# A change to a kernel

A Trainium2 kernel in raw Bass. Each change is traced through the code before it is run; then its result is given, and at the end why.

## The inputs

From the reference program:

~~~python
D_MODEL = 1024
BATCH = 1
SEQ = 1024
DEPTH = 2
DEC_BATCH = 8
DEC_SEQ = 8
PAST_LEN = 2048
PAGE_SIZE = 128
CONV_DIM = D_MODEL // 4
CONV_GROUPS = 4
CONV_W = 3
HG_WIDTH = D_MODEL // 4
HG_HEADS = 4
HG_DK = HG_WIDTH // HG_HEADS
HG_DV = HG_WIDTH // HG_HEADS
HG_CHUNK = 64
ATT_WIDTH = D_MODEL // 2
HEAD_DIM = 64
N_HEADS = ATT_WIDTH // HEAD_DIM
N_KV = 4
KV_WIDTH = N_KV * HEAD_DIM
IDX_HEADS = 8
IDX_DIM = 32
TOPK_MAX = 256
Q_BLOCK = 128
MIX_WIDTH = CONV_DIM + HG_WIDTH + ATT_WIDTH
N_MEM = 256
X_HEADS = 4
X_HEAD_DIM = 128
X_WIDTH = X_HEADS * X_HEAD_DIM
D_FF = 4 * D_MODEL
ROPE_THETA = 10000.0
LN_EPS = 1e-5
DN_ALPHA = (2 * DEPTH) ** 0.25
DN_BETA = (8 * DEPTH) ** -0.25
SPLIT_SIZES = (CONV_DIM, CONV_DIM, CONV_DIM, HG_WIDTH, HG_WIDTH, HG_WIDTH, HG_WIDTH,
               ATT_WIDTH, KV_WIDTH, KV_WIDTH, IDX_HEADS * IDX_DIM, IDX_DIM, IDX_HEADS)
SPLIT_POINTS = tuple(int(s) for s in np.cumsum(SPLIT_SIZES)[:-1])
N_IN = sum(SPLIT_SIZES)
F32 = jnp.float32
~~~

The reference program's inputs, by name, type and shape:

~~~text
x_prompt: float32 [1, 1024, 1024]
x_sample: float32 [8, 8, 1024]
cache_k: float32 [2, 160, 128, 4, 64]
cache_v: float32 [2, 160, 128, 4, 64]
cache_kidx: float32 [2, 160, 128, 32]
state_hgrn: float32 [2, 8, 4, 64, 64]
state_conv: float32 [2, 8, 2, 256]
cache_mem_k: float32 [2, 8, 256, 4, 128]
cache_mem_v: float32 [2, 8, 256, 4, 128]
page_table: int32 [8, 16]
mem_prompt: float32 [1, 256, 1024]
w_in: float32 [2, 1024, 3112]
w_conv: float32 [2, 3, 256]
hg_lb_logits: float32 [2, 256]
hg_norm: float32 [2, 256]
w_out: float32 [2, 1024, 1024]
ln1_g: float32 [2, 1024]
ln1_b: float32 [2, 1024]
w_xq: float32 [2, 1024, 512]
w_xk: float32 [2, 1024, 512]
w_xv: float32 [2, 1024, 512]
w_xo: float32 [2, 512, 1024]
ln2_g: float32 [2, 1024]
ln2_b: float32 [2, 1024]
w_up: float32 [2, 1024, 4096]
w_down: float32 [2, 4096, 1024]
ln3_g: float32 [2, 1024]
ln3_b: float32 [2, 1024]
~~~

## The kernel

This version passes the check below. Parts that the changes do not touch are left out, as marked.

~~~python
from contextlib import ExitStack, contextmanager
import concourse.bass as bass
from concourse import mybir
F32 = mybir.dt.float32
F32R = mybir.dt.float32r
BF16 = mybir.dt.bfloat16
U8 = mybir.dt.uint8
I32 = mybir.dt.int32
ALU = mybir.AluOpType
ACT = mybir.ActivationFunctionType
AX = mybir.AxisListType.X
P = 128
D = 1024
DEPTH = 2
SEQ = 1024
DB, DT = 8, 8
NS = DB * DT
TOK = SEQ + NS
NT = SEQ // P + 1
# ... lines 20 to 24 left out
HD, NKV, NH = 64, 4, 8
# ... lines 26 to 34 left out
EPS = 1e-5
# ... lines 36 to 39 left out
LEVELS = [64, 32, 16, 8, 4, 2, 1]
# ... lines 41 to 61 left out
        self.eng, self.sem, self.n = eng, sem, 0
    def mark(self, ins):
        self.n += 1
        ins.then_inc(self.sem, 1)
    def wait(self):
        self.eng.wait_ge(self.sem, self.n)
# ... lines 68 to 70 left out
def rows(t):
    return P if t < NT - 1 else NS
def build(nc, i, o):
    ctx = ExitStack()
    with ctx:
# ... lines 76 to 84 left out
        kvrow = ctx.enter_context(nc.sbuf_tensor("kv_rows", [P, DB * NPG], I32))
        ps = ctx.enter_context(nc.psum_tensor("ps", [P, 8 * 512], F32))
        sems, stacks, rest = [], [ctx], {}
        s_kit = ctx.enter_context(nc.semaphore("cached_kidx"))
        s_kvp = [ctx.enter_context(nc.semaphore(f"kv_gathered{n}")) for n in range(3)]
        def sem(name):
            s = stacks[-1].enter_context(nc.semaphore(name))
            sems.append(s)
            return s
        def at(region, off, *dims):
            n = 1
            for x in dims:
                n *= x
            base = (OFF[region] if isinstance(region, str) else region) + off
            if base < NHEAD:
                v = ar[:, base:base + n]
            else:
                v = rest["f32"][:, base - NHEAD:base - NHEAD + n]
            if len(dims) == 2:
                v = v.rearrange("p (a b) -> p a b", a=dims[0])
            if len(dims) == 3:
                v = v.rearrange("p (a b c) -> p a b c", a=dims[0], b=dims[1])
            if len(dims) == 4:
                v = v.rearrange("p (a b c d) -> p a b c d", a=dims[0], b=dims[1], c=dims[2])
            return v
        def cs(name):
            return cst[:, CST[name][0]:CST[name][1]]
        def bank(n, w=512):
            return ps[:, n * 512:n * 512 + w]
        def tcol(t):
            return slice(t * P, t * P + rows(t))
# ... lines 116 to 121 left out
        lb, oml = small[:, 4:6], small[:, 6:8]
        eps_t = small[:, 8:9]
# ... lines 124 to 151 left out
                dve.tensor_copy(cst16[:, :], at("A", 0, NCST16)).then_inc(s_cn, 1)
                dve.wait_ge(s_cn, 17)
                dve.tensor_copy(cst16[NS:P, 128 + TOK:], at("A", 0, NCST16)[0:NS, 128 + TOK:])
                dve.tensor_copy(msk[:, :], at("A", NCST16, NMASK))
# ... lines 156 to 216 left out
        with nc.Block() as block:
            @block.sync
            def _(sp):
                X = at("X", 0, NT, D)
# ... lines 221 to 232 left out
def topk(e, dve, ch):
    S, M = e["at"]("S", 0, SOFF + SW), e["at"]("M", 0, 2304 + SW)
# ... lines 235 to 266 left out
    def mark():
        count(ALU.is_gt)
        ch(dve.tensor_scalar(miss, cnt, -1.0, float(TOPK), ALU.mult, ALU.add))
        ch(dve.tensor_scalar(miss, miss, BIG, None, ALU.mult))
        for i, (off, w, moff) in enumerate(sel):
            x, u, t16 = S[:, off:off + w], M16[:, moff:moff + w], tie[:, 0:w]
            ch.mark(dve.tensor_scalar(u, x, thr[:, i:i + 1], BIG, ALU.is_lt, ALU.mult))
            ch(dve.tensor_scalar(t16, x, thr[:, i:i + 1], BIG, ALU.is_equal, ALU.mult))
            ch(dve.tensor_tensor_scan(x, t16, t16, 0.0, ALU.add, ALU.max))
            if i == n - 1:
                ch(dve.tensor_copy(other[NS:P, 0:1], x[0:NS, w - 1:w]))
                ch(dve.tensor_tensor(miss[NS:P, i:i + 1], miss[NS:P, i:i + 1], other[NS:P, 0:1], ALU.subtract))
            ch(dve.scalar_tensor_tensor(t16, x, miss[:, i:i + 1], t16, ALU.is_gt, ALU.mult))
            ch(dve.tensor_tensor(u, u, t16, ALU.max))
    return find, mark
def for_pages(eng, e, first, load, until=None):
# ... lines 283 to 306 left out
def index_block(e):
    nc, i, o, at, bank, tcol, sem, layer = (e[k] for k in ("nc", "i", "o", "at", "bank", "tcol", "sem", "layer"))
    ident, w_idx, ps = e["ident"], e["w_idx"], e["ps"]
    X = at("X", 0, NT, D)
# ... lines 311 to 313 left out
    QKI = at("C", 0, 3, TOK)
# ... lines 315 to 324 left out
    S = at("S", 0, SOFF + SW)
# ... lines 326 to 341 left out
    with nc.Block() as block:
# ... lines 343 to 361 left out
        def _(pe):
# ... lines 363 to 427 left out
            def sample_score(n):
# ... lines 429 to 434 left out
                for rr_ in range(2):
                    part = slice(64 * rr_, 64 * rr_ + 64)
# ... lines 437 to 510 left out
        def _(dve):
# ... lines 512 to 517 left out
            ch(dve.tensor_copy(e["lb"], e["lb_tab"][:, bass.ds(layer, 1), :].rearrange("p l c -> p (l c)")))
            ch(dve.tensor_scalar(e["oml"], e["lb"], -1.0, 1.0, ALU.mult, ALU.add))
# ... lines 520 to 522 left out
            def add(n):
# ... lines 524 to 575 left out
            for pb in range(4):
                for hq in range(4):
                    dst = QB[32 * pb:32 * pb + 32].rearrange("p g (i x y q) -> p g i x y q", i=2, x=2, y=4)
                    src = QKI[32 * hq:32 * hq + 32, 0:2, SEQ:TOK].rearrange("p x (g b q) -> p g x b q", g=2, b=4)
# ... lines 580 to 588 left out
HG_GROUPS = [(0, 3), (3, 6), (6, 9)]
def second(x, m):
    if not m:
        return x
    if len(x.shape) == 2:
        return x.rearrange("p (n a m) -> p n a m", a=2, m=m)[:, :, 1, :]
    return x.rearrange("p c (n a m) -> p c n a m", a=2, m=m)[:, :, :, 1, :]
def mixer_block(e):
    nc, i, o, at, bank, tcol, sem, layer = (e[k] for k in ("nc", "i", "o", "at", "bank", "tcol", "sem", "layer"))
    ident, par, ps = e["ident"], e["par"], e["ps"]
# ... lines 599 to 604 left out
    CH, CB, CC, GQ = (at("C", n * 2 * TOK, 2, TOK) for n in range(4))
    GF, GG = CH, CC
    nU = 2 * (SEQ + 2)
    UP = at("U", 0, 2, SEQ + 2)
    US = at("U", nU, 2, DB, DT + 2)
    GI = at("G", 0, NT, 256)
    w0 = par[:, 0:6].rearrange("p (j c) -> p j c", j=3)
    hgn = par[:, 6:8]
    cst0 = par[:, 8:8 + 4 * DB].rearrange("p (c b j) -> p c b j", c=2, b=DB)
    s_wl = e["s_wl"]
    s_fp, s_fe, s_up, s_ue, s_rp, s_re, s_rot = (sem(n) for n in (
        "feat_done", "feat_copied", "tok_done", "tok_copied", "rot_turned", "rot_copied", "rotated"))
    s_krd = [sem(f"k_rows_out{n}") for n in range(2)]
# ... lines 618 to 643 stand in the diff
        for gg, (ta, tb) in enumerate(HG_GROUPS):
            for nn in range(8):
                for t in range(ta, tb):
# ... lines 647 to 652 stand in the diff
            for n, (c0, w) in enumerate(WBLK):
                if n >= 2:
                    if n == 2:
                        sp.wait_ge(s_fp, 4)
                    if n == 3:
                        sp.wait_ge(s_fp, 8)
                    if n == 4:
                        sp.wait_ge(s_up, NT)
                    if n == 5:
                        sp.wait_ge(s_up, 2 * NT)
# ... lines 663 to 676 left out
            sp.wait_ge(s_cv, 1)
# ... lines 678 to 696 left out
        def _(pe):
# ... lines 698 to 714 left out
            def turn(n, t, chunks):
# ... lines 716 to 747 left out
            na = 0
            def heads_att(t, lhs, rhs, c0, m):
                nonlocal na
                R = rows(t)
                if na >= 2:
                    pe.wait_ge(s_ad, na - 1)
# ... lines 754 to 797 stand in the diff
                    for h in range(4):
                        c, hh = h // 2, h % 2
                        ins = pe.matmul(bank(7)[64 * hh:64 * hh + 64, c * HD:(c + 1) * HD],
                                        KHT[:, t % 2, h * HD:(h + 1) * HD], GI[:, t, h * HD:(h + 1) * HD],
# ... lines 802 to 824 stand in the diff
                        if n:
# ... lines 826 to 844 stand in the diff
            dst = [CH, CB, CC, GQ, GF, GG]
            nf = [0]
            def feat():
                f = nf[0]
                nf[0] += 1
                act.wait_ge(s_fp, f + 1)
                if f == 8:
                    act.wait_ge(s_cu, 1)
                act.copy(dst[f // 2][:, f % 2, :], ps[:, (f % 2) * 1536:(f % 2) * 1536 + TOK]).then_inc(s_fe, 1)
            def turned(n, t, chunks):
                act.wait_ge(s_rp, n + 1)
                src = bank(n % 2, chunks * P).rearrange("p (c s) -> p c s", c=chunks)[:, :, 0:rows(t)]
                if chunks == 2:
                    act.copy(kT[:, :, tcol(t)], src).then_inc(s_re, 1)
                else:
                    act.mul(qT[:, :, tcol(t)], src, -(HD ** -0.5)).then_inc(s_re, 1)
            for _ in range(8):
                feat()
            for n in range(2):
                for t in range(NT):
                    u, R = NT * n + t, rows(t)
                    act.wait_ge(s_up, u + 1)
                    if u >= 2:
                        act.wait_ge(s_rot, u - 1)
                    if n == 0:
                        act.copy(V[0:R, t, :], bank(6 + u % 2)[0:R, 256:512])
                        act.copy(zk[0:R, u % 2, 0:256], bank(6 + u % 2)[0:R, 0:256]).then_inc(s_ue, 1)
                    else:
                        act.copy(zk[0:R, u % 2, :], bank(6 + u % 2)[0:R, :]).then_inc(s_ue, 1)
                    if t >= 2:
                        turned(NT * n + t - 2, t - 2, 2 + 2 * n)
                for t in (NT - 2, NT - 1):
                    turned(NT * n + t, t, 2 + 2 * n)
# ... lines 878 to 880 left out
            act.activation(GF, GF, ACT.Sigmoid).then_inc(s_sg, 1)
            for t in range(NT):
                u, R = 2 * NT + t, rows(t)
                act.wait_ge(s_up, u + 1)
# ... lines 885 to 928 stand in the diff
            ch = chains(e, pool, "pool")
            ch.mark(pool.memset(UP[:, :, 0:2], 0.0))
# ... lines 931 to 933 left out
            for c in range(2):
                ch.mark(pool.tensor_tensor(UP[:, c, 2:], CH[:, c, 0:SEQ], CC[:, c, 0:SEQ], ALU.mult))
                ins = pool.tensor_tensor(US[:, c, :, 2:], CH[:, c, SEQ:TOK].rearrange("p (b s) -> p b s", b=DB),
                                         CC[:, c, SEQ:TOK].rearrange("p (b s) -> p b s", b=DB), ALU.mult)
                ch(ins)
            pool.engine_nop().then_inc(s_cu, 1)
            def rotate(n, t, w):
# ... lines 941 to 961 left out
                else:
# ... lines 963 to 975 left out
                    pool.engine_nop().then_inc(s_rot, 1)
# ... lines 977 to 980 left out
            for c in range(2):
                for part in range(3):
                    a = 512 * part
                    if part < 2:
                        dst, src, n = CB[:, c, a:a + 512], lambda j: UP[:, c, a + j:a + j + 512], 512
                    else:
                        dst, src, n = (CB[:, c, SEQ:TOK].rearrange("p (b s) -> p b s", b=DB),
# ... lines 988 to 991 left out
                    ch(pool.tensor_scalar(a0, src(0), w0[:, 0, c:c + 1], None, ALU.mult))
                    ch(pool.tensor_scalar(a1, src(1), w0[:, 1, c:c + 1], None, ALU.mult))
                    ch(pool.tensor_tensor(a0, a0, a1, ALU.add))
                    ch(pool.tensor_scalar(a1, src(2), w0[:, 2, c:c + 1], None, ALU.mult))
                    ch(pool.tensor_tensor(a0, a0, a1, ALU.add))
                    ch(pool.tensor_tensor(dst, dst, a0, ALU.mult))
            pool.engine_nop().then_inc(s_cv, 1)
# ... lines 999 to 1063 stand in the diff
            ch = chains(e, dve, "dve")
            find, mark = topk(e, dve, ch)
            ch.mark(dve.tensor_scalar(e["krow"], e["krow"], float(NPHYS * ID), None, ALU.add))
            find()
            mark()
            ch.mark(dve.tensor_scalar(M16[:, 0:P], e["causal"], -1.0, None, ALU.mult))
# ... lines 1070 to 1082 stand in the diff
                    ch.mark(dve.tensor_tensor(KH[:, c, v].rearrange("p (n m) -> p n m", m=m),
# ... lines 1084 to 1154 stand in the diff
    ident, ident16 = e["ident"], e["ident16"]
    qT, kT, V = at("X", 0, 4, TOK), at("X", 4 * TOK, 2, TOK), at("X", 6 * TOK, NT, 256)
    YT = at("A", 0, KC, TOK)
    M16 = at("M", 0, 2304 + SW).bitcast(BF16)
    KV = [[at(*x, NPG // 2, 512) for x in half] for half in (
        (("W", 0), ("W", 4096)), (("C", 0), ("C", 4096)), (("X", 0), ("S", 0)))]
    Pb, PT = at("S", 0, 3, 2, SEQ), at("G", 0, 4, 512)
# ... lines 1162 to 1169 left out
    for n, (t, c) in enumerate(units):
        W = (t + 1) * P
# ... lines 1172 to 1182 left out
    s_kp = e["s_kvp"]
# ... lines 1184 to 1195 left out
    with nc.Block() as block:
# ... lines 1197 to 1214 left out
        def _(pe):
            def scores(ci):
# ... lines 1217 to 1220 left out
                for hh in range(2):
                    part = slice(64 * hh, 64 * hh + 64)
# ... lines 1223 to 1225 left out
            def turn(q):
# ... lines 1227 to 1233 left out
            def values(q):
                n, tiles = groups[q]
                t, c = units[n]
                pe.wait_ge(s_ga, q + 1)
                if c == 0 and t >= 2 and q == groups_of[n][0]:
                    pe.wait_ge(s_ye, t - 1)
                for k, (j, hh) in enumerate(tiles):
                    kv = 2 * (c // 2) + hh
                    ins = pe.matmul(bank(6 + t % 2)[64 * hh:64 * hh + 64, c * P:(c + 1) * P],
                                    V[:, j, kv * HD:(kv + 1) * HD], PT[:, q % 4, k * P:(k + 1) * P],
                                    start=(j == 0), stop=(j == t), skip_group_check=True)
                ins.then_inc(s_pv, 1)
# ... lines 1246 to 1337 left out
        def _(act):
            def exp(n, hh):
                t, c = units[n]
                W = (t + 1) * P
# ... lines 1342 to 1472 left out
        sem = e["sem"]
        self.in_, self.var, self.root, self.unit, self.ready = (
            sem(name + x) for x in ("_params", "_var", "_root", "_unit", "_ready"))
        self.st = e["stat"][:, 40:64].rearrange("p (a b) -> p a b", a=2)
# ... lines 1477 to 1482 left out
        R, k = rows(t), t % 2
# ... lines 1484 to 1491 left out
        R, k = rows(t), t % 2
# ... lines 1493 to 1497 left out
        R, k = rows(t), t % 2
# ... lines 1499 to 1507 left out
        R = rows(t)
# ... lines 1509 to 1514 left out
def out_block(e):
    nc, i, o, at, bank, tcol, sem, layer = (e[k] for k in ("nc", "i", "o", "at", "bank", "tcol", "sem", "layer"))
    ident, ps = e["ident"], e["ps"]
    X, YT = at("X", 0, NT, D), at("A", 0, KC, TOK)
# ... lines 1519 to 1527 left out
    s_op, s_oa, s_ht, s_he = (sem(n) for n in ("out_done", "out_added", "h_turned", "h_copied"))
# ... lines 1529 to 1637 left out
def cross_block(e):
    nc, i, o, at, bank, tcol, sem, layer = (e[k] for k in ("nc", "i", "o", "at", "bank", "tcol", "sem", "layer"))
    ident, ps = e["ident"], e["ps"]
    X, HT = at("X", 0, NT, D), at("A", 0, KC, TOK)
# ... lines 1642 to 1654 left out
    s_sk, s_sv = [sem(f"mem_keys{n}") for n in range(4)], [sem(f"mem_values{n}") for n in range(4)]
    s_qp, s_qe, s_qm = (sem(n) for n in ("xq_done", "xq_copied", "xq_masked"))
    s_sp, s_sb, s_mx, s_ex, s_pn, s_tp, s_te, s_pv, s_pe, s_xp, s_xa, s_ht, s_he, s_vb = (sem(n) for n in (
        "xs_done", "xs_batch", "xs_max", "xs_exp", "xp_scaled", "xp_turned", "xp_copied", "xo_done", "xo_copied",
        "xproj_done", "xproj_added", "h2_turned", "h2_copied", "xv_batch"))
# ... lines 1660 to 1729 left out
            def values(t):
                pe.wait_ge(s_te, t + 1)
                if t:
                    pe.wait_ge(s_pe, t)
                if t < NT - 1:
                    for h in range(XH):
                        for a in range(2):
                            ins = pe.matmul(bank(4)[:, h * P:(h + 1) * P], MV[:, a, h * P:(h + 1) * P],
                                            PT[:, 2 * h + a, :], start=(a == 0), stop=(a == 1))
                    ins.then_inc(s_pv, 1)
                else:
                    for b in range(DB):
                        pe.wait_ge(s_sv[b % 4], 16 * (b // 4 + 1))
                        for h in range(XH):
                            for a in range(2):
                                ins = pe.matmul(bank(4)[:, h * P + b * DT:h * P + (b + 1) * DT],
                                                SV[b % 4][:, a, h * P:(h + 1) * P],
                                                PT[:, 2 * h + a, b * DT:(b + 1) * DT], start=(a == 0), stop=(a == 1))
                        ins.then_inc(s_vb, 1)
# ... lines 1749 to 1871 left out
    nc, i, o, at, bank, tcol, sem, layer = (e[k] for k in ("nc", "i", "o", "at", "bank", "tcol", "sem", "layer"))
    ps = e["ps"]
# ... lines 1874 to 1887 left out
    s_ub, s_rl, s_sq, s_qh, s_ql, s_dn, s_ad = (sem(n) for n in (
        "up_halves", "up_relu", "u_squared", "u_high", "u_low", "down_done", "down_added"))
# ... lines 1890 to 2131 left out
    ins = {k: nc.dram_tensor("in_" + k, v.shape, mybir.dt.from_np(v.dtype), kind="ExternalInput").ap()
           for k, v in arrays.items()}
# ... lines 2134 to 2144 left out
~~~

## The check

Each version is built for the chip and then run in the instruction-level simulator with its race detector on. The run must end, and the outputs must be finite and agree with the reference within bounds. A version can fail by a data race, a semaphore race, a deadlock, NaN or inf, wrong values, a read of memory that it has not written, or a refusal by the build. The simulator fills memory that was never written with NaN and refuses most reads of bytes that still belong to an earlier tile.

## Change 1, to the kernel above

~~~diff
--- before.py
+++ after.py
@@ -618,26 +618,31 @@
     s_qs, s_kd, s_tk = sem("hg_qk_scaled"), sem("hg_end_diff"), sem("topk_tiles_done")
     s_cu, s_cv, s_co = (sem(n) for n in ("conv_u", "conv_done", "mix_out"))
     s_hin, s_oa = sem("hg_state_in"), sem("hg_sample_att_o")
-    s_sg, s_lf, s_kk, s_b, s_D, s_E, s_G = (sem(n) for n in (
-        "hg_sigmoid", "hg_logf", "hg_gate", "hg_cumsum", "hg_diff", "hg_exp", "hg_level"))
+    s_sg, s_lf, s_kk, s_b, s_E, s_G = (sem(n) for n in (
+        "hg_sigmoid", "hg_logf", "hg_gate", "hg_cumsum", "hg_exp", "hg_level"))
+    s_D = [sem(f"hg_diff{c}") for c in range(2)]
+    s_kx, s_e0, s_gg, s_nv, s_nl = (sem(n) for n in (
+        "hg_end_exp", "hg_start_exp", "hg_gate_out", "hg_mean_sq", "hg_mean_sq_log"))
     s_hz, s_ap, s_ad, s_kp, s_ke, s_pp, s_sv, s_op, s_oe = (sem(n) for n in (
         "hg_zeroed", "hg_att", "hg_att_kept", "hg_k_turned", "hg_k_copied", "hg_update", "hg_state", "hg_o", "hg_o_copied"))
     s_vb, s_n1, s_n2, s_n3, s_n4 = (sem(n) for n in ("hg_v_spread", "hg_sq", "hg_sum", "hg_rs", "hg_norm"))
-    BB = at("W", 0, 2, TOK)
+    BB = at("S", 2 * TOK, 2, TOK)
+    KH = at("W", 0, 2, TOK)
     QT = at("W", 2 * TOK, 2, TOK)
-    KH = at("W", 4 * TOK, 2, TOK)
-    S0 = at("W", 6 * TOK, DB, 2, HD)
-    VB = at("W", 6 * TOK + 1024, DB, HD)
+    S0 = at("W", 4 * TOK, DB, 2, HD)
+    VB = at("S", 2 * TOK, 4, DB, HD)
     E0 = at("A", 4 * TOK, 2, TOK)
-    GL = [at("A", 6 * TOK, 2, 384), at("S", 2 * TOK, 2, 384), at("A", 6 * TOK + 768, 2, 384)]
+    GL = [at("C", 0, 2, 384), at("S", 4 * TOK, 2, 384), at("C", 768, 2, 384)]
+    VT = [at("C", 1536, 2, P), at("C", 1792, 2, P)]
     KK = at("S", 0, 2, TOK)
     YT = at("A", 0, KC, TOK)
-    att = at("U", 0, 4, 512)
-    slot = lambda t: t % 3 if t < NT - 1 else 3
-    KHT = at("S", 2 * TOK + 768, 2, 256)
+    KHT = at("W", 7552, 2, 256)
     lvl = lambda n: e["msk"][:, n * P:(n + 1) * P]
+    def att(t):
+        k = t % 6 if t < NT - 1 else 6
+        return at("U", 512 * k, 512) if k < 4 else at("W", 6016 + 512 * (k - 4), 512)
     def st(n):
-        return (at("U", 2048, 2, 64), at("W", 6 * TOK + 1536, 2, 64))[n % 2]
+        return (at("U", 2048, 2, 64), at("W", 5888, 2, 64))[n % 2]
     zk, rk, tr = at("G", 0, 2, 512), at("G", 1024, 2, 512), at("S", SOFF + SW, 2, 512)
     def products_until(g, n):
         c = 0
@@ -647,6 +652,33 @@
                     c += not (t == NT - 1 and nn and LEVELS[nn - 1] >= DT)
                 if (gg, nn) == (g, n):
                     return c
+    def level_view(L, x, c0):
+        g, n = (L - 1) // 7, (L - 1) % 7 + 1
+        ta, tb = HG_GROUPS[g]
+        m = LEVELS[n - 1]
+        ww = min(tb * P, TOK) - ta * P if m < DT or g < 2 else 2 * P
+        return [x[:, c, c0:c0 + ww].rearrange("p (n a m) -> p n a m", a=2, m=m) for c in range(2)]
+    def diff(eng, ch, L, c):
+        g, n = (L - 1) // 7, (L - 1) % 7 + 1
+        m = LEVELS[n - 1]
+        if L > 3:
+            eng.wait_ge(s_ap, products_until((L - 4) // 7, (L - 4) % 7 + 1))
+        out, b = level_view(L, GL[L % 3], 0)[c], level_view(L, BB, HG_GROUPS[g][0] * P)[c]
+        nb = b.shape[1]
+        ref = b[:, :, 0, m - 1:m].broadcast_to([P, nb, m])
+        ch.mark(eng.tensor_tensor(out[:, :, 0, :], ref, b[:, :, 0, :], ALU.subtract))
+        ch.mark(eng.tensor_tensor(out[:, :, 1, :], b[:, :, 1, :], ref, ALU.subtract))
+        ch.wait()
+        eng.engine_nop().then_inc(s_D[c], 1)
+    slots = [(g, n) for g in range(3) for n in range(8)]
+    work = {k: [] for k in range(len(slots) + 6)}
+    for g, (ta, tb) in enumerate(HG_GROUPS):
+        first, stride = (8 * g + 9, 2) if g < 2 else (8 * g + 8, 1)
+        for k, t in enumerate(range(ta, tb)):
+            for job, d in (("turn", 0), ("out", 1), ("norm", 2), ("unit", 3 if g == 2 else 4)):
+                work[first + stride * k + d].append((job, t))
+    todo = lambda k, *kinds: [t for job in kinds for what, t in work[k] if what == job]
+    nlev = lambda k: 7 * slots[k][0] + slots[k][1] if k < len(slots) and slots[k][1] else None
     with nc.Block() as block:
         @block.sync
         def _(sp):
@@ -754,44 +786,58 @@
                 cols = slice(t * P - c0, t * P - c0 + R)
                 for h in range(4):
                     c, hh = h // 2, h % 2
-                    part = slice(64 * hh, 64 * hh + 64)
-                    ins = pe.matmul(second(bank(2 * (na % 2) + hh)[0:R, c * P:c * P + R], m), lhs[part, c, cols],
+                    part, a = slice(64 * hh, 64 * hh + 64), 1024 * (na % 2) + 512 * hh + 256 * c
+                    ins = pe.matmul(second(ps[0:R, a:a + R], m), lhs[part, c, cols],
                                     second(rhs[part, c, cols], m), start=True, stop=True)
                 ins.then_inc(s_ap, 1)
                 na += 1
-            def tile_out(t):
+            def turn_k(t):
                 R = rows(t)
-                if t >= 1:
+                if t == 0:
+                    pe.wait_ge(s_qs, 1)
+                else:
                     pe.wait_ge(s_ke, t)
+                if squared:
+                    pe.wait_ge(s_nv, squared)
                 for c in range(2):
                     ins = pe.transpose(bank(4)[0:R, c * P:(c + 1) * P], KH[:, c, tcol(t)], ident)
                 ins.then_inc(s_kp, 1)
-                if t:
+            def tile_out(t):
+                R = rows(t)
+                pe.wait_ge(s_ad, products_until(t // 3, 7))
+                if t == 0:
+                    pe.wait_ge(s_hin, 16)
+                else:
                     pe.wait_ge(s_sv, t)
                     pe.wait_ge(s_oe, t)
+                def values(c, hh):
+                    h, part = 2 * c + hh, slice(64 * hh, 64 * hh + 64)
+                    return pe.matmul(bank(5 + hh)[part, c * P:c * P + R], GI[0:R, t, h * HD:(h + 1) * HD],
+                                     att(t)[0:R, hh * 256 + c * P:hh * 256 + c * P + R],
+                                     start=True, stop=False, skip_group_check=True)
                 for c in range(2):
-                    for hh in range(2):
-                        h, part = 2 * c + hh, slice(64 * hh, 64 * hh + 64)
-                        out = bank(5 + hh)[part, c * P:c * P + R]
-                        if hh == 0 and c and t == NT - 1:
-                            pe.wait_ge(s_oa, 2)
-                        ins = pe.matmul(out, GI[0:R, t, h * HD:(h + 1) * HD],
-                                        att[0:R, slot(t), hh * 256 + c * P:hh * 256 + c * P + R],
-                                        start=True, stop=False, skip_group_check=True)
-                        if t < NT - 1:
-                            ins = pe.matmul(out, st(t)[part, c, :], QT[part, c, tcol(t)], start=False, stop=True,
-                                            skip_group_check=True)
-                    if t == NT - 1:
-                        ins.then_inc(s_oa, 1)
-                        pe.wait_ge(s_oa, 2 * c + 1)
+                    if t < NT - 1:
+                        for hh in range(2):
+                            values(c, hh)
                         for hh in range(2):
                             part = slice(64 * hh, 64 * hh + 64)
-                            for b in range(DB):
-                                ins = pe.matmul(bank(5 + hh)[part, c * P + b * DT:c * P + (b + 1) * DT],
-                                                S0[part, b, c, :], QT[part, c, SEQ + b * DT:SEQ + (b + 1) * DT],
-                                                start=False, stop=(b == DB - 1), skip_group_check=True)
-                        if c == 0:
-                            ins.then_inc(s_oa, 1)
+                            ins = pe.matmul(bank(5 + hh)[part, c * P:c * P + R], st(t)[part, c, :],
+                                            QT[part, c, tcol(t)], start=False, stop=True, skip_group_check=True)
+                        continue
+                    if c:
+                        pe.wait_ge(s_oa, 2)
+                    for hh in range(2):
+                        ins = values(c, hh)
+                    ins.then_inc(s_oa, 1)
+                    pe.wait_ge(s_oa, 2 * c + 1)
+                    for hh in range(2):
+                        part = slice(64 * hh, 64 * hh + 64)
+                        for b in range(DB):
+                            ins = pe.matmul(bank(5 + hh)[part, c * P + b * DT:c * P + (b + 1) * DT],
+                                            S0[part, b, c, :], QT[part, c, SEQ + b * DT:SEQ + (b + 1) * DT],
+                                            start=False, stop=(b == DB - 1), skip_group_check=True)
+                    if c == 0:
+                        ins.then_inc(s_oa, 1)
                 ins.then_inc(s_op, 1)
                 pe.wait_ge(s_ke, t + 1)
                 if t < NT - 1:
@@ -802,23 +848,31 @@
                                         start=True, stop=True)
                     ins.then_inc(s_pp, 1)
                 else:
+                    pe.wait_ge(s_vb, 4)
                     for c in range(2):
                         for hh in range(2):
                             h = 2 * c + hh
-                            pe.wait_ge(s_vb, h + 1)
-                            ins = pe.matmul(bank((7, 4)[c])[64 * hh:64 * hh + 64, :],
+                            ins = pe.matmul(bank((7, 0)[c])[64 * hh:64 * hh + 64, :],
                                             KHT[0:NS, t % 2, h * HD:(h + 1) * HD],
-                                            VB[0:NS].rearrange("p b v -> p (b v)"), start=True, stop=True)
-                            ins.then_inc(s_pp, 1)
-            for g, (ta, tb) in enumerate(HG_GROUPS):
-                for n in range(8):
+                                            VB[0:NS, h].rearrange("p b v -> p (b v)"), start=True, stop=True)
+                    ins.then_inc(s_pp, 1)
+            def mean_square(t):
+                R = rows(t)
+                pe.wait_ge(s_n1, t + 1)
+                pe.wait_ge(s_ke, turned)
+                if t:
+                    pe.wait_ge(s_nv, t)
+                pe.matmul(bank(4)[:, 256:512].rearrange("p (c s) -> p c s", c=2)[:, :, 0:R], e["cs"]("heads"),
+                          QT[:, :, tcol(t)], start=True, stop=True).then_inc(s_n2, 1)
+            turned = squared = 0
+            pe.wait_ge(s_kk, 1)
+            for k in range(len(work)):
+                if k < len(slots):
+                    g, n = slots[k]
+                    ta, tb = HG_GROUPS[g]
                     m = LEVELS[n - 1] if n else 0
                     if n:
                         pe.wait_ge(s_G, 7 * g + n)
-                    else:
-                        pe.wait_ge(s_kk, 1)
-                        if g == 0:
-                            pe.wait_ge(s_hz, 1)
                     for t in range(ta, tb):
                         if t == NT - 1 and m >= DT:
                             continue
@@ -826,19 +880,16 @@
                             heads_att(t, GL[(7 * g + n) % 3], GL[(7 * g + n) % 3], ta * P, m)
                         else:
                             heads_att(t, KK, GQ, 0, 0)
-                pe.wait_ge(s_ad, na)
-                if g == 0:
-                    pe.wait_ge(s_qs, 1)
-                    pe.wait_ge(s_hin, 16)
-                for t in range(ta, tb):
+                if k == len(slots):
+                    pe.wait_ge(s_ad, na)
+                for t in todo(k, "turn"):
+                    turn_k(t)
+                    turned = t + 1
+                for t in todo(k, "out"):
                     tile_out(t)
-            pe.wait_ge(s_n1, 1)
-            pe.wait_ge(s_sv, NT)
-            for n in range(2):
-                for a, b in ((0, 512), (512, 1024), (1024, TOK)):
-                    ins = pe.matmul(ps[:, n * 1536 + a:n * 1536 + b], e["cs"]("heads"), QT[:, n, a:b],
-                                    start=True, stop=True)
-            ins.then_inc(s_n2, 1)
+                for t in todo(k, "norm"):
+                    mean_square(t)
+                    squared = t + 1
         @block.scalar
         def _(act):
             ch = chains(e, act, "act")
@@ -885,44 +936,58 @@
                 act.copy(GI[0:R, t, :], bank(6 + u % 2, 256)[0:R, :]).then_inc(s_ue, 1)
             act.wait_ge(s_kk, 1)
             act.activation(GF, GF, ACT.Ln).then_inc(s_lf, 1)
+            act.preload_act_table_set("natural_log_exp_and_others")
+            def level(L):
+                g, n = (L - 1) // 7, (L - 1) % 7 + 1
+                ta, tb = HG_GROUPS[g]
+                ww = min(tb * P, TOK) - ta * P if LEVELS[n - 1] < DT or g < 2 else 2 * P
+                x = GL[L % 3][:, :, 0:ww]
+                act.wait_ge(s_D[0], L)
+                act.wait_ge(s_D[1], L)
+                act.activation(x, x, ACT.Exp).then_inc(s_E, 1)
             feat()
+            level(1)
             feat()
-            act.wait_ge(s_b, 1)
-            act.activation(E0, BB, ACT.Exp).then_inc(s_E, 1)
             act.wait_ge(s_kd, 1)
-            act.activation(KH, KH, ACT.Exp).then_inc(s_E, 1)
-            for g, (ta, tb) in enumerate(HG_GROUPS):
-                w = min(tb * P, TOK) - ta * P
-                for n in range(1, 8):
-                    ww = w if LEVELS[n - 1] < DT or g < 2 else 2 * P
-                    x = GL[(7 * g + n) % 3][:, :, 0:ww]
-                    act.wait_ge(s_D, 7 * g + n)
-                    act.activation(x, x, ACT.Exp).then_inc(s_E, 1)
-                if g == 2:
+            act.activation(KH, KH, ACT.Exp).then_inc(s_kx, 1)
+            act.wait_ge(s_fp, 12)
+            act.activation(E0, BB, ACT.Exp).then_inc(s_e0, 1)
+            def k_turned(t):
+                R = rows(t)
+                act.wait_ge(s_kp, t + 1)
+                if t >= 2:
+                    act.wait_ge(s_pp, t - 1)
+                act.copy(KHT[0:R, t % 2, :], bank(4, 256)[0:R, :]).then_inc(s_ke, 1)
+            def o_copied(t):
+                R = rows(t)
+                act.wait_ge(s_op, t + 1)
+                for hh in range(2):
+                    part = slice(64 * hh, 64 * hh + 64)
+                    src = bank(5 + hh, 256)[part].rearrange("p (c s) -> p c s", c=2)[:, :, 0:R]
+                    ins = act.activation(QT[part, :, tcol(t)], src, ACT.Square)
+                    if hh:
+                        ins.then_inc(s_n1, 1)
+                    ins = act.copy(YT[part, 2:4, tcol(t)], src)
+                ins.then_inc(s_oe, 1)
+            def root(t):
+                x = KH[:, :, tcol(t)]
+                act.wait_ge(s_nv, t + 1)
+                act.activation(x, VT[t % 2][:, :, 0:rows(t)], ACT.Ln).then_inc(s_nl, 1)
+                act.wait_ge(s_nl, t + 1)
+                act.activation(x, x, ACT.Exp, scale=-0.5).then_inc(s_n3, 1)
+            for k in range(len(work)):
+                if k + 1 < len(slots) and slots[k + 1][1] and k:
+                    level(nlev(k + 1))
+                for t in todo(k, "turn"):
+                    k_turned(t)
+                for t in todo(k, "out"):
+                    o_copied(t)
+                for t in todo(k, "norm"):
+                    root(t)
+                if k == 7:
                     act.wait_ge(s_fe, 12)
                     act.activation(GG, GG, ACT.Sigmoid).then_inc(s_sg, 1)
-                for t in range(ta, tb):
-                    R = rows(t)
-                    act.wait_ge(s_kp, t + 1)
-                    if t >= 2:
-                        act.wait_ge(s_pp, t - 1)
-                    act.copy(KHT[0:R, t % 2, :], bank(4, 256)[0:R, :]).then_inc(s_ke, 1)
-                    act.wait_ge(s_op, t + 1)
-                    for hh in range(2):
-                        part = slice(64 * hh, 64 * hh + 64)
-                        ins = act.copy(YT[part, 2:4, tcol(t)],
-                                       bank(5 + hh, 256)[part].rearrange("p (c s) -> p c s", c=2)[:, :, 0:R])
-                    ins.then_inc(s_oe, 1)
-            act.wait_ge(s_oe, NT)
-            act.activation(QT, YT[:, 2:4, :], ACT.Square).then_inc(s_n1, 1)
-            act.wait_ge(s_n2, 1)
-            for n in range(2):
-                ins = act.activation(E0[:, n, :], ps[:, n * 1536:n * 1536 + TOK], ACT.Identity,
-                                     bias=e["eps_t"], scale=1.0 / HD)
-                ch.mark(ins)
-            ch.wait()
-            ch(act.activation(KH, E0, ACT.Ln))
-            act.activation(KH, KH, ACT.Exp, scale=-0.5).then_inc(s_n3, 1)
+                    act.preload_act_table_set("natural_log_exp_and_others")
             keep(e, ch, "act")
         @block.gpsimd
         def _(pool):
@@ -999,65 +1064,46 @@
             pool.wait_ge(s_co, 64)
             ch(pool.memset(st(0), 0.0))
             pool.memset(at("U", 0, 2048), 0.0).then_inc(s_hz, 1)
-            pool.wait_ge(s_sg, 1)
-            pool.wait_ge(s_tk, 1)
-            ch(pool.tensor_scalar(KK, GF, -1.0, 1.0, ALU.mult, ALU.add))
-            for c in range(2):
-                ch.mark(pool.tensor_scalar(KK[:, c, :], KK[:, c, :], e["oml"][:, c:c + 1], None, ALU.mult))
-                ch.mark(pool.tensor_scalar(GF[:, c, :], GF[:, c, :], e["oml"][:, c:c + 1], e["lb"][:, c:c + 1],
-                                           ALU.mult, ALU.add))
-            ch.wait()
-            pool.engine_nop().then_inc(s_kk, 1)
+            def mult(L):
+                g, n = (L - 1) // 7, (L - 1) % 7 + 1
+                out, kk, q = (level_view(L, x, c0) for x, c0 in (
+                    (GL[L % 3], 0), (KK, HG_GROUPS[g][0] * P), (GQ, HG_GROUPS[g][0] * P)))
+                pool.wait_ge(s_E, L)
+                for c in range(2):
+                    ch.mark(pool.tensor_tensor(out[c][:, :, 0, :], out[c][:, :, 0, :], kk[c][:, :, 0, :], ALU.mult))
+                    ch.mark(pool.tensor_tensor(out[c][:, :, 1, :], out[c][:, :, 1, :], q[c][:, :, 1, :], ALU.mult))
+                ch.wait()
+                pool.engine_nop().then_inc(s_G, 1)
             pool.wait_ge(s_b, 1)
-            for g, (ta, tb) in enumerate(HG_GROUPS):
-                w = min(tb * P, TOK) - ta * P
-                def views(n, x, c0):
-                    m = LEVELS[n - 1]
-                    ww = w if m < DT or g < 2 else 2 * P
-                    return [x[:, c, c0:c0 + ww].rearrange("p (n a m) -> p n a m", a=2, m=m) for c in range(2)]
-                def diff(n):
-                    m = LEVELS[n - 1]
-                    L = 7 * g + n
-                    if L == 2:
-                        pool.wait_ge(s_fp, 12)
-                        pool.wait_ge(s_up, 3 * NT)
-                    if L > 3:
-                        pool.wait_ge(s_ap, products_until((L - 4) // 7, (L - 4) % 7 + 1))
-                    out, b = views(n, GL[L % 3], 0), views(n, BB, ta * P)
+            diff(pool, ch, 1, 1)
+            diff(pool, ch, 2, 1)
+            mult(1)
+            pool.wait_ge(s_fp, 12)
+            pool.wait_ge(s_up, 3 * NT)
+            pool.memset(at("W", 6016, 1536), 0.0).then_inc(s_hz, 1)
+            for k in range(len(work)):
+                L = nlev(k)
+                if L and L + 2 <= 21:
+                    diff(pool, ch, L + 2, 1)
+                if L and L + 1 <= 21:
+                    mult(L + 1)
+                if k == len(slots) - 1:
+                    pool.wait_ge(s_D[0], 21)
+                    pool.wait_ge(s_D[1], 21)
+                    for h in range(4):
+                        pool.tensor_tensor(VB[0:NS, h],
+                                           GI[0:NS, NT - 1, h * HD:(h + 1) * HD].unsqueeze(1).broadcast_to([NS, DB, HD]),
+                                           e["cs"]("batch")[0:NS].unsqueeze(2).broadcast_to([NS, DB, HD]), ALU.mult
+                                           ).then_inc(s_vb, 1)
+                if k == 8:
+                    pool.wait_ge(s_sg, 2)
                     for c in range(2):
-                        nb = b[c].shape[1]
-                        ref = b[c][:, :, 0, m - 1:m].broadcast_to([P, nb, m])
-                        ch.mark(pool.tensor_tensor(out[c][:, :, 0, :], ref, b[c][:, :, 0, :], ALU.subtract))
-                        ch.mark(pool.tensor_tensor(out[c][:, :, 1, :], b[c][:, :, 1, :], ref, ALU.subtract))
+                        ch.mark(pool.tensor_scalar(GG[:, c, :], GG[:, c, :], hgn[:, c:c + 1], None, ALU.mult))
                     ch.wait()
-                    pool.engine_nop().then_inc(s_D, 1)
-                def mult(n):
-                    out, k, q = views(n, GL[(7 * g + n) % 3], 0), views(n, KK, ta * P), views(n, GQ, ta * P)
-                    for c in range(2):
-                        ch.mark(pool.tensor_tensor(out[c][:, :, 0, :], out[c][:, :, 0, :], k[c][:, :, 0, :], ALU.mult))
-                        ch.mark(pool.tensor_tensor(out[c][:, :, 1, :], out[c][:, :, 1, :], q[c][:, :, 1, :], ALU.mult))
-                    ch.wait()
-                    pool.engine_nop().then_inc(s_G, 1)
-                for n in range(8):
-                    if n < 7:
-                        diff(n + 1)
-                    if n:
-                        pool.wait_ge(s_E, 2 + 7 * g + n)
-                        mult(n)
-            for h in range(4):
-                if h == 0:
-                    pool.wait_ge(s_hin, 16)
-                else:
-                    pool.wait_ge(s_pp, NT - 1 + h)
-                pool.tensor_tensor(VB[0:NS], GI[0:NS, NT - 1, h * HD:(h + 1) * HD].unsqueeze(1).broadcast_to([NS, DB, HD]),
-                                   e["cs"]("batch")[0:NS].unsqueeze(2).broadcast_to([NS, DB, HD]), ALU.mult
-                                   ).then_inc(s_vb, 1)
-            pool.wait_ge(s_sg, 2)
-            for c in range(2):
-                ch.mark(pool.tensor_scalar(GG[:, c, :], GG[:, c, :], hgn[:, c:c + 1], None, ALU.mult))
-            ch.wait()
-            pool.wait_ge(s_n1, 1)
-            pool.tensor_tensor(YT[:, 2:4, :], YT[:, 2:4, :], GG, ALU.mult).then_inc(s_n4, 1)
+                for t in todo(k, "norm"):
+                    x = YT[:, 2:4, tcol(t)]
+                    pool.wait_ge(s_oe, t + 1)
+                    pool.tensor_tensor(x, x, GG[:, :, tcol(t)], ALU.mult).then_inc(s_n4, 1)
             keep(e, ch, "pool")
         @block.vector
         def _(dve):
@@ -1070,13 +1116,23 @@
             ch.mark(dve.memset(M16[:, P:2 * P], 0.0))
             ch(dve.tensor_scalar(M16[:, 2 * P:3 * P], e["causal"], -1.0, None, ALU.mult))
             dve.engine_nop().then_inc(s_tk, 1)
+            dve.wait_ge(s_sg, 1)
+            ch(dve.tensor_scalar(KK, GF, -1.0, 1.0, ALU.mult, ALU.add))
+            for c in range(2):
+                ch.mark(dve.tensor_scalar(KK[:, c, :], KK[:, c, :], e["oml"][:, c:c + 1], None, ALU.mult))
+                ch.mark(dve.tensor_scalar(GF[:, c, :], GF[:, c, :], e["oml"][:, c:c + 1], e["lb"][:, c:c + 1],
+                                          ALU.mult, ALU.add))
+            ch.wait()
+            dve.engine_nop().then_inc(s_kk, 1)
             dve.wait_ge(s_lf, 1)
-            dve.wait_ge(s_up, 3 * NT)
             for c in range(2):
                 ins = dve.tensor_tensor_scan(BB[:, c, :], e["start16"], GF[:, c, :], 0.0, ALU.mult, ALU.add)
-            ins.then_inc(s_b, 1)
-            dve.wait_ge(s_b, 1)
-            dve.wait_ge(s_fp, 12)
+                ch.mark(ins)
+            ch.wait()
+            dve.engine_nop().then_inc(s_b, 1)
+            diff(dve, ch, 1, 0)
+            diff(dve, ch, 2, 0)
+            dve.wait_ge(s_up, 3 * NT)
             for c in range(2):
                 for v, n, m in ((slice(0, SEQ), NT - 1, P), (slice(SEQ, TOK), DB, DT)):
                     bv = BB[:, c, v].rearrange("p (n m) -> p n m", m=m)
@@ -1084,71 +1140,90 @@
                                               bv[:, :, m - 1:m].broadcast_to([P, n, m]), bv, ALU.subtract))
             ch.wait()
             dve.engine_nop().then_inc(s_kd, 1)
-            dve.wait_ge(s_cv, 1)
-            ch.mark(dve.tensor_copy(YT[:, 0:2, :], CB))
             na = 0
-            dve.wait_ge(s_hz, 1)
-            for g, (ta, tb) in enumerate(HG_GROUPS):
-                for n in range(8):
-                    m = LEVELS[n - 1] if n else 0
-                    for t in range(ta, tb):
-                        if t == NT - 1 and m >= DT:
-                            continue
-                        R = rows(t)
-                        dve.wait_ge(s_ap, na + 1)
-                        if g and n == 0:
-                            dve.wait_ge(s_op, t - 2)
-                        src = ps[:, 1024 * (na % 2):1024 * (na % 2) + 1024].rearrange("p (b s) -> p b s", b=2)
-                        out = att[:, slot(t), :].rearrange("p (b s) -> p b s", b=2)
-                        q = second(lvl(n)[0:R, 0:R], m)
-                        for b in range(2):
-                            ins = dve.copy_predicated(
-                                second(out[0:R, b, :].rearrange("p (c s) -> p c s", c=2)[:, :, 0:R], m),
-                                q.unsqueeze(1).broadcast_to([R, 2, *q.shape[1:]]),
-                                second(src[0:R, b, 0:256].rearrange("p (c s) -> p c s", c=2)[:, :, 0:R], m))
-                        ins.then_inc(s_ad, 1)
-                        na += 1
-                    if g == 0 and n == 2:
-                        dve.wait_ge(s_E, 2)
-                        ch.mark(dve.tensor_tensor(QT, GQ, E0, ALU.mult))
-                        ch(dve.tensor_tensor(KH, KK, KH, ALU.mult))
-                        dve.engine_nop().then_inc(s_qs, 1)
-                for t in range(ta, tb):
-                    if t < NT - 1:
-                        dve.wait_ge(s_pp, t + 1)
-                        if t == 0:
-                            dve.wait_ge(s_E, 1)
-                        if t >= 1:
-                            dve.wait_ge(s_op, t)
-                            dve.wait_ge(s_sv, t)
-                        for c in range(2):
-                            ins = dve.scalar_tensor_tensor(st(t + 1)[:, c, :], st(t)[:, c, :],
-                                                           E0[:, c, t * P + P - 1:t * P + P],
-                                                           bank(7)[:, c * HD:(c + 1) * HD], ALU.mult, ALU.add)
-                            if c == 0:
-                                ch.mark(ins)
-                        ins.then_inc(s_sv, 1)
-                    else:
-                        dve.wait_ge(s_op, NT)
-                        for c in range(2):
-                            x = S0[:, :, c, :]
-                            last = E0[:, c, SEQ:TOK].rearrange("p (b s) -> p b s", b=DB)[:, :, DT - 1:DT]
-                            ch(dve.tensor_tensor(x, x, last.broadcast_to([P, DB, HD]), ALU.mult))
-                        dve.wait_ge(s_pp, NT - 1 + 4)
-                        for c in range(2):
-                            x = S0[:, :, c, :]
-                            ins = dve.tensor_tensor(x, x, bank((7, 4)[c]).rearrange("p (b s) -> p b s", b=DB), ALU.add)
-                            if c == 0:
-                                ch.mark(ins)
-                        ins.then_inc(s_sv, 1)
-            dve.wait_ge(s_n3, 1)
+            def keep_att(t, n):
+                nonlocal na
+                R, m = rows(t), LEVELS[n - 1] if n else 0
+                dve.wait_ge(s_ap, na + 1)
+                if n == 0:
+                    if t == 0:
+                        dve.wait_ge(s_hz, 1)
+                    if t == 4:
+                        dve.wait_ge(s_hz, 2)
+                    if 6 <= t < NT - 1:
+                        dve.wait_ge(s_op, t - 5)
+                src = ps[0:R, 1024 * (na % 2):1024 * (na % 2) + 1024].rearrange("p (i s) -> p i s", i=4)[:, :, 0:R]
+                out = att(t)[0:R].rearrange("p (i s) -> p i s", i=4)[:, :, 0:R]
+                q = lvl(n)[0:R, 0:R].unsqueeze(1).broadcast_to([R, 4, R])
+                dve.copy_predicated(second(out, m), second(q, m), second(src, m)).then_inc(s_ad, 1)
+                na += 1
+            def state(t):
+                if t < NT - 1:
+                    dve.wait_ge(s_pp, t + 1)
+                    if t == 0:
+                        dve.wait_ge(s_e0, 1)
+                    if t >= 1:
+                        dve.wait_ge(s_op, t)
+                        dve.wait_ge(s_sv, t)
+                    for c in range(2):
+                        ins = dve.scalar_tensor_tensor(st(t + 1)[:, c, :], st(t)[:, c, :],
+                                                       E0[:, c, t * P + P - 1:t * P + P],
+                                                       bank(7)[:, c * HD:(c + 1) * HD], ALU.mult, ALU.add)
+                        if c == 0:
+                            ch.mark(ins)
+                    ins.then_inc(s_sv, 1)
+                    return
+                dve.wait_ge(s_op, NT)
+                for c in range(2):
+                    x = S0[:, :, c, :]
+                    last = E0[:, c, SEQ:TOK].rearrange("p (b s) -> p b s", b=DB)[:, :, DT - 1:DT]
+                    ch(dve.tensor_tensor(x, x, last.broadcast_to([P, DB, HD]), ALU.mult))
+                dve.wait_ge(s_pp, NT)
+                for c in range(2):
+                    x = S0[:, :, c, :]
+                    ins = dve.tensor_tensor(x, x, bank((7, 0)[c]).rearrange("p (b s) -> p b s", b=DB), ALU.add)
+                    if c == 0:
+                        ch.mark(ins)
+                ins.then_inc(s_sv, 1)
+            def unit(t):
+                x, r, v = QT[:, :, tcol(t)], KH[:, :, tcol(t)], VT[t % 2][:, :, 0:rows(t)]
+                dve.wait_ge(s_n3, t + 1)
+                dve.wait_ge(s_nv, t + 1)
+                ch(dve.tensor_tensor(x, r, v, ALU.mult))
+                ch(dve.scalar_tensor_tensor(x, x, -0.5, r, ALU.mult, ALU.mult))
+                ch(dve.scalar_tensor_tensor(x, x, 1.5, r, ALU.add, ALU.mult))
+                dve.wait_ge(s_n4, t + 1)
+                y = YT[:, 2:4, tcol(t)]
+                ch.mark(dve.tensor_tensor(y, y, x, ALU.mult))
+            for k in range(len(work)):
+                L = nlev(k)
+                if L and L + 2 <= 21:
+                    diff(dve, ch, L + 2, 0)
+                if k < len(slots):
+                    g, n = slots[k]
+                    for t in range(*HG_GROUPS[g]):
+                        if t < NT - 1 or n == 0 or LEVELS[n - 1] < DT:
+                            keep_att(t, n)
+                if k == 1:
+                    dve.wait_ge(s_kx, 1)
+                    ch(dve.tensor_tensor(KH, KK, KH, ALU.mult))
+                if k == 2:
+                    dve.wait_ge(s_e0, 1)
+                    ch(dve.tensor_tensor(QT, GQ, E0, ALU.mult))
+                    dve.engine_nop().then_inc(s_qs, 1)
+                if k == 3:
+                    dve.wait_ge(s_cv, 1)
+                    ch.mark(dve.tensor_copy(YT[:, 0:2, :], CB))
+                for t in todo(k, "out"):
+                    state(t)
+                for t in todo(k, "norm"):
+                    dve.wait_ge(s_n2, t + 1)
+                    dve.tensor_scalar(VT[t % 2][:, :, 0:rows(t)],
+                                      bank(4)[:, 256:512].rearrange("p (c s) -> p c s", c=2)[:, :, 0:rows(t)],
+                                      1.0 / HD, EPS, ALU.mult, ALU.add).then_inc(s_nv, 1)
+                for t in todo(k, "unit"):
+                    unit(t)
             ch.wait()
-            for c in range(2):
-                ch(dve.tensor_tensor(QT[:, c, :], KH[:, c, :], E0[:, c, :], ALU.mult))
-                ch(dve.scalar_tensor_tensor(QT[:, c, :], QT[:, c, :], -0.5, KH[:, c, :], ALU.mult, ALU.mult))
-                ch(dve.scalar_tensor_tensor(QT[:, c, :], QT[:, c, :], 1.5, KH[:, c, :], ALU.add, ALU.mult))
-            dve.wait_ge(s_n4, 1)
-            ch(dve.tensor_tensor(YT[:, 2:4, :], YT[:, 2:4, :], QT, ALU.mult))
             keep(e, ch, "dve")
 def attend_block(e):
     nc, i, o, at, bank, tcol, sem, layer = (e[k] for k in ("nc", "i", "o", "at", "bank", "tcol", "sem", "layer"))
~~~

### Trace

1. Hunks in diff order.
   - Declarations: `s_D` becomes two semaphores, and `s_kx`, `s_e0`, `s_gg`, `s_nv`, `s_nl` are new. BB, KH, S0, VB, GL, VT, KHT, `att` and `st(1)` get new addresses.
   - Helpers: `level_view`, `diff` and a `work` table.
   - PE: products split at 256 columns, `turn_k`, `tile_out`, `mean_square`; banks 0-7.
   - ACT: `level`, `k_turned`, `o_copied`, `root`, table preloads.
   - Pool: `mult`, half of `diff`, a second memset, VB, GG, YT.
   - DVE: KK/GF, scan, half of `diff`, `keep_att`, `state`, mean square, `unit`.

2. Addresses, with TOK=1088.
   - W: KH 0-2176, QT 2176-4352, S0 4352-5376, st(1) 5888-6016, att slots 4, 5 and 6 6016-7552, KHT 7552-8064. The attend views reach W 8192, so this fits.
   - S: KK 0-2176, BB 2176-4352, GL[1] 4352-5120. VB 2176-4224 lies on BB.
   - C: GL[0] 0-768, GL[2] 768-1536, VT 1536-2048, all inside GF (0-2176).
   - Overlays to test are VB/BB, GL and VT/GF, and W against the weights.

3. May GL[0], GL[2] or VT destroy GF? The scan is GF's last reader. It is marked, waited for, then `s_b` rises. DVE's diffs follow it and Pool waits `s_b` first. Closed.

4. May VB destroy BB? Pool waits `s_D[0]` and `s_D[1]` at 21 in trip 23. DVE reached diff 21 after its k=2 wait on `s_e0`, so ACT's read of BB is over too, and the end differences preceded `s_kd`. Closed.

5. KH is written after `s_up` 3*NT, with the `s_fp` 12 wait removed. Are weights still there? The loader's waits (`s_fp` 4, 8, `s_up` NT, 2*NT) fit two alternating halves of W: blocks 0, 2, 4 in the first and 1, 3, 5 in the second. ACT's order puts feats 10 and 11 after the GI units, so they use block 5, in the second half. KH ends at 2176, in the half released by `s_up` 27. QT crosses 4096, but it is written after `s_e0`, issued after ACT's `act.wait_ge(s_fp, 12)`. The late memset waits for both. The load lines themselves are left out.

6. S0 moves from W 6528 to 4352. Its DMA wait is in a left-out part of sync. If that wait is not `s_fp` 12, block 5 could be hit. The printed lines cannot settle this.

7. Levels and slots. For L=4, both diffs wait for `products_until(0,1)`=6, so GL[1]'s products are finished. ACT waits both `s_D` at L, `mult(L)` waits `s_E` L (only levels raise it now) and PE waits `s_G` L. First trips: diffs 1 and 2 and mult 1 come before the loop; trip 1 gives diff 3, exp 2, mult 2. At k=7 Pool's mult(8) waits for an exp that ACT issues in k=8; ACT's k=7 needs only `s_fe` 12, and diff 8 was made in trip 6. At k=15, mult(15) waits for ACT k=16; `root(2)` before it needs PE's k=15 mean, whose level 14 was multiplied in Pool's k=14. No cycle.

8. Does the `work` table stay in range? Turns fall at 9, 11, 13, 17, 19, 21, 24, 25, 26; outs one later, norms two. Last unit is 26+3=29, and keys run to 29. Group 0's out at 10 waits `s_ad` 24, the group's 8*3 products.

9. Att reuse: tile 6 takes slot 0 and waits `s_op` 1 (tile 0 read); tile 7 waits `s_op` 2. Masks cover the same cells each time, and tile 8 has its own slot. Slots 0-3 are zeroed before `s_hz` 1, the W slots before `s_hz` 2, waited at t=4; later tiles follow on DVE.

10. Products: column 1024*(na%2)+512*hh+256*c, read as four runs of 256, order 2*hh+c. `att` is read at hh*256+c*128, which agrees. `copy_predicated` spans two banks; the Trainium skill says one instruction may read several PSUM banks. Each operand is a partition dimension and at most three free ones. A PE bank pair is rewritten only after `s_ad` na-1. The wait that keeps the first products off ACT's feat copies in banks 0-5 is not in the printed lines.

11. Accumulation in banks 5 and 6: for c=0, values with start, then the state matmul without start; c=1's start comes after that group closed. The skill states that a first matmul clears bits over bank and quadrant, so this order matters and holds. For t=8 `s_oa` goes 1, 2, 3 around the row-tile change, and c=1's values wait for 2.

12. Bank 4 is shared: transposes in 0-255, mean square in 256-511. Different columns still collide by the skill's bank × quadrant rule. `turn_k` waits `s_nv` for every issued mean square, so DVE has left. `mean_square` waits `s_ke` for every issued turn, so ACT has left. At k=26: turn 8 waits `s_nv` 6, and mean 6 waits `s_ke` 9; ACT's `k_turned(8)` needs `s_pp` 7, from out 6 in trip 25. It proceeds.

13. Last state: bank 0 is reused after `s_ad` na at k=24. `s_pp` counts 8+1=9=NT, matching DVE's wait. VB has four increments and PE waits 4. The state waits `s_op` t and `s_sv` t before reusing `st`.

14. Norm data: ACT squares into QT after `s_op` t+1, past PE's last read of those columns. The Square of hh=0 precedes the counted one on ACT, whose queue is strict FIFO. `root` overwrites KH columns only after `s_kp`. VT[t%2] at norm 8 (k=28) follows unit 6 (k=27), which waited `s_n3` 7; norm 5 (23) follows unit 3 (21). EPS enters in DVE's `tensor_scalar`; `unit` computes r*(1.5-0.5*v*r*r) as before. YT is multiplied by GG after `s_oe`, by x after `s_n4`, and GG was scaled at k=8, ahead of the first norm at k=11.

15. Operands: Pool touches only SBUF. DVE reads one PSUM tensor per instruction. `preload_act_table_set` names a set the skill lists, with exp and ln. Whether the builder accepts the call is not printed. The sigmoid at k=7 is followed by another preload. st(0)'s memset reaches PE through `s_hz`, DVE and `s_ad`.

16. Weighing: no fault follows from the printed lines. The riskiest new access is the transposes and mean squares sharing bank 4, closed by `pe.wait_ge(s_nv, squared)` and `pe.wait_ge(s_ke, turned)`. What stays open is S0's DMA at its new address, a possible race on block 5's weights, and after that the preload call. The forecast is a pass.

Verdict before the run: it passes the check (chance of passing: 75 in 100).

### Result

The version passed the check. It also gave the right result on a Trainium2 chip.

## Why change 1 passed

A near version failed with a data race:

~~~text
PsumBankConflict: PSUM bank conflict (core 0): Activation READ(ps) and the earlier DVE READ(ps) both use PSUM bank 4, partitions 0-31, and nothing orders them: the earlier instruction is DVE instruction #730 and engine Activation is only synchronized with DVE instructions through #727.
[cut]
~~~

From that version to this one:

~~~diff
--- before.py
+++ after.py
@@ -800,5 +800,4 @@
                 if squared:
                     pe.wait_ge(s_nv, squared)
-                    pe.wait_ge(s_nl, squared)
                 for c in range(2):
                     ins = pe.transpose(bank(4)[0:R, c * P:(c + 1) * P], KH[:, c, tcol(t)], ident)
@@ -864,5 +863,4 @@
                 if t:
                     pe.wait_ge(s_nv, t)
-                    pe.wait_ge(s_nl, t)
                 pe.matmul(bank(4)[:, 256:512].rearrange("p (c s) -> p c s", c=2)[:, :, 0:R], e["cs"]("heads"),
                           QT[:, :, tcol(t)], start=True, stop=True).then_inc(s_n2, 1)
@@ -974,8 +972,6 @@
             def root(t):
                 x = KH[:, :, tcol(t)]
-                act.wait_ge(s_n2, t + 1)
-                ins = act.activation(x, bank(4)[:, 256:512].rearrange("p (c s) -> p c s", c=2)[:, :, 0:rows(t)], ACT.Ln,
-                                     bias=e["eps_t"], scale=1.0 / HD)
-                ins.then_inc(s_nl, 1)
+                act.wait_ge(s_nv, t + 1)
+                act.activation(x, VT[t % 2][:, :, 0:rows(t)], ACT.Ln).then_inc(s_nl, 1)
                 act.wait_ge(s_nl, t + 1)
                 act.activation(x, x, ACT.Exp, scale=-0.5).then_inc(s_n3, 1)
~~~

Bank 4 is the place most easily broken. PE transposes into columns 0-255 and writes the mean square into 256-511; ACT reads the first range, DVE the second. The deciding rule is in the message and the Trainium skill's PSUM page, which agree: two engines may not use one bank and quadrant unordered, even for two reads of different columns.

In the near version `root` waited only for `s_n2` and ran `Ln` straight from `bank(4)[:, 256:512]`, while DVE's `tensor_scalar` into VT read the same columns after the same semaphore. Nothing ordered the two. The message names Activation READ and DVE READ on bank 4, with ACT synchronized only through #727 and DVE at #730; the ACT instruction is that `Ln`, since the block's other ACT read of bank 4 beside the mean squares, in `k_turned`, is ordered by the waits named below.

Here `root` has `act.wait_ge(s_nv, t + 1)` and reads `VT[t % 2]` in SBUF, so DVE alone reads the mean square. ACT's remaining bank 4 read, in `k_turned`, follows `s_kp`, and `turn_k` first does `pe.wait_ge(s_nv, squared)`. In the other direction `mean_square` does `pe.wait_ge(s_ke, turned)`. The dropped `s_nl` waits had kept PE off ACT's bank read, which no longer exists. VT's slot is rewritten only after `unit(t - 2)`, which waited `s_n3`.

The trace in hindsight. The forecast was right. Step 12 decided it: it applied the bank × quadrant rule to bank 4 and closed it with the `s_nv` and `s_ke` waits. It did not ask where `root` reads its input, the pair that failed in the near version; step 14 treated VT's reuse, the EPS term and the order of `root`'s write into KH, but not the source of its `Ln`. Steps 5 and 6 rested on left-out weight and state loads, step 10 on a left-out PE wait, step 15 on unseen builder behaviour. The pass settles that the build accepts the preload call and that the checker finds no race at S0's new address or in banks 0-5; the chip run gave the right result.

To carry over. When a PSUM bank is shared by several jobs, list every engine that touches it, readers included, and find an ordering wait for each pair; two engines waiting on the same producer semaphore are not ordered with each other.
